# Two-block sequence model forward pass ending in a 32-expert mixture-of-experts layer

A Trainium2 kernel in Tile, and a series of changes to it. Each change is traced through the code, then its result is given.

The kernel streams weights by DMA from the sync queue, forms fp32 products on the tensor engine (many as three products of split high and low parts), and evacuates PSUM banks through the scalar and vector engines. In the last part, 16 groups of two experts run in a Python loop: `gather` collects tokens with one-hot matrices, `up`, `glu`, `act_t` and `down` run the experts, and `scatter` adds into four accumulator banks. Expert weights arrive in pages that rotate over 17 slots; slot 0 is the fixed region `page2[:, 1]`, and the other 16 are tiles with one slot per tag. A conditional block in `overflow` handles experts with more than 64 tokens, with three pages of its own. Semaphores and slot waits are generated from the tile accesses, and `load_pages` decides in code order when the next pages are requested.

## The inputs

The reference program's inputs, by name, type and shape:

~~~text
x: float32 [1, 256, 1024]
norm_mix_pre: float32 [1, 1024]
norm_mix_post: float32 [1, 1024]
norm_ffn_pre: float32 [1, 1024]
norm_ffn_post: float32 [1, 1024]
w_in: float32 [1, 1024, 3104]
conv_a: float32 [1, 3, 512]
gate_up_fwd: float32 [1, 16, 256]
gate_bias_fwd: float32 [1, 256]
gate_up_bwd: float32 [1, 16, 256]
gate_bias_bwd: float32 [1, 256]
gla_head_norm: float32 [1, 128]
w_out: float32 [1, 1024, 1024]
w_up: float32 [1, 1024, 5632]
conv_ffn: float32 [1, 3, 5632]
w_down: float32 [1, 2816, 1024]
p_2: float32 [1, 1, 256, 256]
positions_2: int32 [1, 256]
norm_mix_g_2: float32 [1, 1024]
w_in_2: float32 [1, 1024, 1448]
q_norm_g_2: float32 [1, 256]
w_uq_2: float32 [1, 256, 768]
kv_norm_g_2: float32 [1, 128]
w_ukv_2: float32 [1, 128, 1024]
conv_w_2: float32 [1, 4, 512]
conv_b_2: float32 [1, 512]
w_mq_2: float32 [1, 4, 128, 128]
w_mk_2: float32 [1, 4, 128, 128]
w_mv_2: float32 [1, 4, 128, 128]
b_igate_2: float32 [1, 4]
b_fgate_2: float32 [1, 4]
mh_norm_g_2: float32 [1, 512]
ml_skip_2: float32 [1, 512]
w_o_2: float32 [1, 1024, 1024]
norm_ffn_g_2: float32 [1, 1024]
w_router_group_2: float32 [1, 1024, 4]
b_router_group_2: float32 [1, 4]
w_router_expert_2: float32 [1, 1024, 32]
b_router_expert_2: float32 [1, 32]
w_gate_e_2: float32 [1, 32, 1024, 256]
w_up_e_2: float32 [1, 32, 1024, 256]
w_down_e_2: float32 [1, 32, 256, 1024]
norm_ple_g_2: float32 [1, 1024]
w_ple_2: float32 [1, 256, 1024]
w_ple_gate_2: float32 [1, 1024, 1024]
final_norm_g_2: float32 [1024]
~~~

## The kernel

This version passes the check below. Parts that the changes do not touch are left out, as marked.

~~~python
import math
from contextlib import ExitStack
import numpy as np
import concourse.bass as bass
import concourse.tile as tile
from concourse import mybir
FT = mybir.dt.float32
FR = mybir.dt.float32r
BF = mybir.dt.bfloat16
I32 = mybir.dt.int32
U32 = mybir.dt.uint32
AF = mybir.ActivationFunctionType
OP = mybir.AluOpType
AX = mybir.AxisListType
PSUM = bass.MemoryType.PSUM
T = 256
D = 1024
KT = 8
FF = 22
EPS = 1e-6
LAG = 2
COLS = {}
def _col_layout():
    at = 0
    for name, n in (("g_mix", 8), ("g_mix_post", 8), ("g_ffn", 8), ("g_ffn_post", 8), ("conv_a", 12),
                    ("gate_bias", 4), ("head_norm", 1), ("conv_ffn", 132), ("g_mix2", 8), ("g_q", 2),
                    ("g_kv", 1), ("conv_w", 16), ("conv_b", 4), ("mh_norm", 4), ("ml_skip", 4),
                    ("g_moe", 8), ("g_ple", 8), ("gate_if", 2), ("rope", 4), ("slot", 16)):
        COLS[name] = (at, n)
        at += n
    return at
NCOL = _col_layout()
class Act:
    SETS = {AF.Exp: "natural_log_exp_and_others", AF.Ln: "natural_log_exp_and_others", AF.Silu: "silu_and_others",
            AF.Tanh: "silu_and_others", AF.Sin: "silu_and_others"}
    def __init__(self, tc):
        self.tc, self.eng = tc, tc.nc.scalar
        self.dma_start = self.eng.dma_start
        self.now, self.users, self.load, self.block = None, [], None, None
    def order(self, later, earlier):
        self.tc.add_manual_dep(later, earlier.name, mybir.DependencyInfo(mybir.DependencyClass.NoSync,
                                                                         mybir.DependencyReason.DATA), reason="table set")
    def table(self, name):
        b = self.tc.nc.cur_bb
        if b is not self.block:
            self.block, self.users, self.load = b, [], None
        if name != self.now:
            ld = self.eng.preload_act_table_set(name).ins
            for u in self.users:
                self.order(ld, u)
            self.now, self.users, self.load = name, [], ld
# ... lines 52 to 61 left out
class Kern:
    def __init__(self, ctx, tc, I, out, dump=None):
        self.ctx, self.tc, self.I, self.out, self.dump = ctx, tc, I, out, dump
        self.nc = tc.nc
        self.V, self.A, self.PE, self.SP, self.G = self.nc.vector, Act(tc), self.nc.tensor, self.nc.sync, self.nc.gpsimd
    def col(self, name, i=0, rows=slice(None)):
        at, n = COLS[name]
        return self.cols[rows, at + i:at + i + 1]
    def copy_r(self, out, in_, scale=1.0):
        self.A.activation(out, in_, AF.Copy, scale=scale)
    def split(self, hl, src, scale=None):
        if scale is None:
            self.A.activation(hl[:, 0], src, AF.Copy)
            self.V.tensor_tensor(hl[:, 1], src, hl[:, 0].bitcast(FT), op=OP.subtract)
        else:
            self.A.activation(hl[:, 0], src, AF.Copy, scale=scale)
            self.V.scalar_tensor_tensor(hl[:, 1], src, scale, hl[:, 0].bitcast(FT), op0=OP.mult, op1=OP.subtract)
    def mm3(self, ps, wH, wL, xH, xL, first, last):
        mm = self.PE.matmul
        mm(ps, wH, xH, start=first, stop=False, skip_group_check=True)
        mm(ps, wH, xL, start=False, stop=False, skip_group_check=True)
        mm(ps, wL, xH, start=False, stop=last, skip_group_check=True)
    def mm(self, ps, lhsT, rhs, first=True, last=True):
        self.PE.matmul(ps, lhsT, rhs, start=first, stop=last, skip_group_check=True)
    def rsqrt(self, out, src):
        self.A.activation(out, src, AF.Ln, bias=self.epsc[:, 0:1])
        self.A.activation(out, out, AF.Exp, scale=-0.5)
    def acc(self, name="acc"):
        return self.pp.tile([128, 512], FT, name=name, tag="acc", bufs=4)
    def bank(self, name="mm"):
        return self.pp.tile([128, 512], FT, name=name, tag="mm", bufs=4)
    def stream_init(self, raw, hl):
        self.raw_bufs, self.hl_bufs = raw, hl
        self.pages, self.where = [], []
        self.n_load = self.n_prep = self.n_take = 0
        self.raw_t, self.hl_t = {}, {}
    def stream_add(self, dram, n_units):
        for u in range(n_units):
            if u % 2 == 0:
                self.pages.append((dram[u // 2], min(2, n_units - u)))
            self.where.append((len(self.pages) - 1, u % 2))
    def _load(self):
        j = self.n_load
        if j < len(self.pages):
            src, n = self.pages[j]
            t = self.wring.tile([128, 2048], FT, name="raw", tag="raw", bufs=self.raw_bufs)
            self.SP.dma_start(t[:, 0:n * 1024], src[:, 0:n * 1024])
            self.raw_t[j] = t
            self.n_load += 1
    def _prep(self):
# ... lines 112 to 115 left out
        hl = self.wring.tile([128, 2, 1024], FR, name="hl", tag="hl", bufs=self.hl_bufs)
# ... lines 117 to 119 left out
        if i == self.pages[pg][1] - 1:
            del self.raw_t[pg]
            while self.n_load < min(len(self.pages), pg + 1 + self.raw_bufs):
                self._load()
    def take(self):
        u = self.n_take
        while self.n_prep <= u:
            self._prep()
        self.n_take += 1
        return self.hl_t.pop(u)
    def pump(self):
        while self.n_prep < min(self.n_take + self.hl_bufs - 1, len(self.where)):
            self._prep()
    def strips(self, extra=None, bank=None):
        bank = bank or self.bank
        ps = [bank(), bank()]
        for j in range(4):
            w = self.take().rearrange("p a (k n) -> p a k n", k=2)
            for k in range(2):
# ... lines 139 to 141 left out
                for s in range(4):
                    ms = slice(s * 128, (s + 1) * 128)
                    self.mm3(ps[s // 2][:, (s % 2) * T:(s % 2 + 1) * T], w[:, 0, k, ms], w[:, 1, k, ms],
                             self.xH[:, kt], self.xL[:, kt], kt == 0 and s % 2 == 0, kt == KT - 1)
            self.pump()
        return [p.rearrange("p (a t) -> p a t", a=2) for p in ps]
    def rows_product(self, acc, hls, acts, first, last):
        for b in range(4):
            for i, (hl, a) in enumerate(zip(hls, acts)):
                for s in range(2):
                    ms = slice((2 * b + s) * 128, (2 * b + s + 1) * 128)
                    self.mm3(acc[b][:, s * T:(s + 1) * T], hl[:, 0, ms], hl[:, 1, ms], a[:, 0], a[:, 1],
                             first and i == 0 and s == 0, last and i == len(hls) - 1)
    def run(self):
        tc, nc, ctx = self.tc, self.nc, self.ctx
        self.const = ctx.enter_context(tc.tile_pool(name="const", bufs=1))
        self.pp = ctx.enter_context(tc.tile_pool(name="psum", bufs=1, space=PSUM))
        self.wring_cm = tc.tile_pool(name="wring", bufs=1, side="right")
# ... lines 160 to 165 left out
        self.lp = ctx.enter_context(tc.tile_pool(name="long", bufs=1, reuse_waits="tile"))
        with tc.tile_pool(name="b1", bufs=1) as self.b1:
            bm_cm = tc.tile_pool(name="bm", bufs=1)
# ... lines 169 to 178 left out
    def consts(self):
        nc, V, A, G = self.nc, self.V, self.A, self.G
        c = self.const
        jp = self.bm.tile([128, 128], I32, name="jp")
        G.iota(jp, pattern=[[1, 128]], base=0, channel_multiplier=-1)
        self.ident = c.tile([128, 128], FT, name="ident")
        V.tensor_scalar(self.ident, jp, 0, None, op0=OP.is_equal)
        self.ident1 = self.bm.tile([128, 128], FT, name="ident1")
        V.tensor_scalar(self.ident1, self.ident, 1.0, None, op0=OP.add)
        self.upper = c.tile([128, 128], I32, name="upper")
        V.tensor_scalar(self.upper, jp, 0, None, op0=OP.is_gt)
        self.ones = c.tile([128, 128], FT, name="ones")
        G.memset(self.ones, 1.0)
        self.onesh = c.tile([128, 128], FT, name="onesh")
        G.memset(self.onesh, 1.0 / 128)
    def mixer(self, bm_cm):
# ... lines 195 to 197 left out
        self.cols = c.tile([128, NCOL], FT, name="cols")
        xT = self.xT = c.tile([128, KT, T], FT, name="xT", tag="c8")
        lr_raw = bm.tile([128, KT, 32], FT, name="lr_raw")
        gup = bm.tile([128, 512], FT, name="gup")
# ... lines 202 to 210 left out
        self.onesD = c.tile([128, 128], FT, name="onesD")
        G.memset(self.onesD, 1.0 / D)
        self.epsc = c.tile([128, 2], FT, name="epsc")
        G.memset(self.epsc[:, 0:1], EPS)
        G.memset(self.epsc[:, 1:2], 1.0)
        xHL = self.lp.tile([128, 2, KT, T], FR, name="xHL", tag="hlA")
        sq = b1.tile([128, KT, T], FT, name="sq", tag="w8", bufs=3)
        lrw = bm.tile([128, 2, KT, 32], FR, name="lrw")
# ... lines 219 to 231 left out
        rb = bm.tile([128, T], FT, name="rb")
        rb2 = bm.tile([128, T], FT, name="rb2")
        rb_b2 = rb[:, None, :].to_broadcast([128, 2, T])
        rb2_b2 = rb2[:, None, :].to_broadcast([128, 2, T])
        lrT = bm.tile([128, T], FT, name="lrT")
        V.memset(lrT, 0.0)
        p_lr = self.acc()
        def lr(kt):
            mm3(p_lr[0:32, 0:T], lrw[:, 0, kt], lrw[:, 1, kt], xH[:, kt], xL[:, kt], kt == 0, kt == KT - 1)
# ... lines 241 to 249 left out
        q = bm.tile([128, 2, T], FT, name="q")
        k = bm.tile([128, 2, T], FT, name="k")
# ... lines 252 to 254 left out
        mn = bm.tile([128, 4, T], FT, name="mn", tag="g4", bufs=6)
        e = bm.tile([128, 4, T], FT, name="e", tag="g4", bufs=6)
        cum = bm.tile([128, 4, 2, 128], FT, name="cum", tag="g4", bufs=6)
        cm = bm.tile([128, 4, 2, 128], FT, name="cm", tag="g4", bufs=6)
        ep = bm.tile([128, 4, T], FT, name="ep", tag="g4", bufs=6)
        en = bm.tile([128, 4, T], FT, name="en", tag="g4", bufs=6)
        fac = bm.tile([128, 4], FT, name="fac")
        qd = bm.tile([128, 2, 2, T], FT, name="qd", tag="m4", bufs=5)
        kd = bm.tile([128, 2, 2, T], FT, name="kd", tag="m4", bufs=5)
        for s in range(4):
            src = ppre[s // 2][:, (s % 2) * T:(s % 2 + 1) * T]
            A.activation(e[:, s], src, AF.Abs, bias=col("gate_bias", s))
            V.tensor_scalar(mn[:, s], src, col("gate_bias", s), 0.0, op0=OP.add, op1=OP.min)
        A.activation(e, e, AF.Exp, scale=-1.0)
        A.activation(e, e, AF.Ln, bias=self.epsc[:, 1:2])
# ... lines 270 to 301 left out
        rcol = bm.tile([128, 2], FT, name="rcol")
        v = bm.tile([128, 2, 512], FT, name="v", tag="m4", bufs=5)
# ... lines 304 to 307 left out
        at = bm.tile([128, 2, 2, 2, 128], FT, name="at")
# ... lines 309 to 320 left out
        ktok = bm.tile([128, 4, 128], FT, name="ktok")
# ... lines 322 to 328 left out
        sgo = bm.tile([128, 4, T], FT, name="sgo", tag="m4", bufs=5)
        for g, pg in enumerate(self.strips()):
            V.tensor_tensor(sgo[:, 2 * g:2 * g + 2], pg, rb_b2, op=OP.mult)
        st = bm.tile([128, 4, T], FT, name="st", tag="m4", bufs=5)
# ... lines 333 to 345 left out
        yHL = self.lp.tile([128, 2, KT, T], FR, name="yHL", tag="hlB")
        cvt = lambda n: bm.tile([128, 2, T], FT, name=n, tag="cv", bufs=5)
# ... lines 348 to 364 left out
        osq = bm.tile([128, 4, T], FT, name="osq", tag="g4", bufs=6)
        ro = bm.tile([128, 4, T], FT, name="ro", tag="g4", bufs=6)
        ob = bm.tile([128, 4, T], FT, name="ob", tag="g4", bufs=6)
# ... lines 368 to 398 left out
        xHL = self.lp.tile([128, 2, KT, T], FR, name="xHL2", tag="hlA")
# ... lines 400 to 403 left out
    def boundary(self, acc, xT, g_post, g_next, xHL):
        V, A, b1, mm, col = self.V, self.A, self.b1, self.mm, self.col
        sq = b1.tile([128, KT, T], FT, name="sqy", tag="w8", bufs=3)
        y = b1.tile([128, KT, T], FT, name="yg", tag="w8", bufs=3)
# ... lines 408 to 415 left out
        r = b1.tile([128, T], FT, name="rp", tag="rp", bufs=2)
        self.rsqrt(r, ps[:, 0:T])
        rb = r[:, None].to_broadcast([128, 2, T])
        self.sq = b1.tile([128, KT, T], FT, name="sqx", tag="w8", bufs=3)
# ... lines 420 to 427 left out
    def norm_factor(self, out):
        ps = self.bank()
        for kt in range(KT):
            self.mm(ps[:, 0:T], self.onesD, self.sq[:, kt], kt == 0, kt == KT - 1)
        self.rsqrt(out, ps[:, 0:T])
    def feed_forward(self):
        V, A, b1, mm, col, tc = self.V, self.A, self.b1, self.mm, self.col, self.tc
        ff_cm = tc.tile_pool(name="ff", bufs=1, reuse_waits="tile")
        ff = ff_cm.__enter__()
        self.b2c_cm = tc.tile_pool(name="b2c", bufs=1, side="right", reuse_waits="tile")
        self.b2c = self.b2c_cm.__enter__()
        r2 = b1.tile([128, T], FT, name="rn", tag="rp", bufs=2)
        acc = [self.acc() for _ in range(4)]
        NG = FF // 2
        aHL = {}
        for n in range(NG + 1):
            if n < NG:
# ... lines 445 to 448 left out
                u = ff.tile([128, 4, T], FT, name="fu", tag="fu", bufs=2)
                w = ff.tile([128, 4, T], FT, name="fw", tag="fw", bufs=2)
# ... lines 451 to 463 left out
                aHL[n] = ff.tile([128, 2, 2, T], FR, name="aHL", tag="aHL", bufs=3)
                self.split(aHL[n], u[:, 2:4])
            if n:
                a = aHL.pop(n - 1)
                if n == NG:
                    self.rows_product(acc, [self.take(), self.take()], [a[:, :, 0], a[:, :, 1]], False, True)
                    self.pump()
                else:
                    for j in range(2):
                        self.rows_product(acc, [self.take()], [a[:, :, j]], n == 1 and j == 0, False)
                        self.pump()
            if n == 2:
# ... lines 476 to 478 left out
        self.r3 = self.b2c.tile([128, T], FT, name="r3")
        self.x2T = self.xT
        xHL = self.lp.tile([128, 2, KT, T], FR, name="x2HL", tag="hlA")
# ... lines 482 to 485 left out
    def bcast_rows(self, ap, n, rows=128):
        return bass.AP(tensor=ap.tensor, offset=ap.offset, ap=[[0, rows], [1, n]])
    def consts2(self, ff):
        V, A, G, SP, c, b2c, I, col = self.V, self.A, self.G, self.SP, self.const, self.b2c, self.I, self.col
        self.w_m = b2c.tile([128, 3, 4, 128], FT, name="w_m")
        SP.dma_start(self.w_m, I["w_m"])
        self.wr = c.tile([128, KT, 36], FT, name="wr")
        SP.dma_start(self.wr, I["w_r"])
        self.br = c.tile([128, 36], FT, name="br")
# ... lines 495 to 498 left out
        pi_ = ff.tile([128, T], I32, name="pos_i", tag="cv", bufs=3)
        G.dma_start(pi_[r], self.bcast_rows(I["pos"], T, 64))
        cs = self.cs = b2c.tile([128, T], FT, name="cs")
        G.memset(cs[0:64], 1.0)
        ang = ff.tile([128, T], FT, name="ang", tag="cv", bufs=3)
        kk = ff.tile([128, T], FT, name="kk", tag="cv", bufs=3)
# ... lines 505 to 509 left out
        for cc in (6.28125, 0.0019350051879882812, 3.0199159795074593e-07):
            V.scalar_tensor_tensor(ang[r], kk[r], -cc, ang[r], op0=OP.mult, op1=OP.add)
        V.tensor_scalar(ang[r], ang[r], col("rope", 2, r), 3.1415925, op0=OP.add, op1=OP.min)
        V.tensor_scalar(ang[r], ang[r], -3.1415925, None, op0=OP.max)
        A.activation(cs[r], ang[r], AF.Sin)
        V.tensor_scalar(cs[r], cs[r], col("rope", 3, r), None, op0=OP.mult)
        tri = self.tri = b2c.tile([128, 384], FT, name="tri")
# ... lines 517 to 520 left out
        sel = self.sel = b2c.tile([128, 4, 128], FT, name="sel")
# ... lines 522 to 524 left out
        rep = self.rep = b2c.tile([128, 64], FT, name="rep")
# ... lines 526 to 528 left out
        mrow = self.mrow = b2c.tile([128, 128], BF, name="mrow")
        mcol = self.mcol = b2c.tile([128, 2, 512], BF, name="mcol")
# ... lines 531 to 535 left out
        self.rows = b2c.tile([128, 3, T], FT, name="rows")
        G.memset(self.rows, 0.0)
    def block2(self):
        tc, nc, c = self.tc, self.nc, self.const
        V, A, G, PE, SP, I = self.V, self.A, self.G, self.PE, self.SP, self.I
        mm, mm3, col = self.mm, self.mm3, self.col
        lp = self.lp
        b2_cm = tc.tile_pool(name="b2", bufs=1, reuse_waits="tile")
# ... lines 544 to 547 left out
        rr = b2.tile([128, 2, T], FT, name="rr")
        cHL = b2.tile([128, 2, 3, T], FR, name="cHL")
        fz, iz, fe, bb, ur = [b2.tile([128, T], FT, name=n, tag="k1", bufs=5) for n in ("fz", "iz", "fe", "bb", "ur")]
        pHL = b2.tile([128, 2, 2, T], FR, name="pHL")
        xm = b2.tile([128, 4, T + 3], FT, name="xm")
        qT = b2.tile([128, 8, T], FT, name="qT")
        kT = b2.tile([128, 8, T], FT, name="kT")
        first_p = [b2.tile([128, 512], FT, name="p", tag="p", bufs=5)]
        first_pt = [b2.tile([128, 384], FT, name="pt", tag="pt", bufs=3)]
        va = b2.tile([128, 2, 512], FT, name="va")
        first_mx = [b2.tile([128, 2, 4], FT, name="mx", tag="mx", bufs=6)]
        pmi, pcq = self.strips()
        self.norm_factor(r3)
        cc = b2.tile([128, 3, T], FT, name="cc", tag="a4", bufs=2)
        csq = b2.tile([128, 3, T], FT, name="csq", tag="a4", bufs=2)
# ... lines 563 to 584 left out
        V.tensor_tensor(ur[64:128], ur[64:128], cs[64:128], op=OP.mult)
        V.tensor_scalar(fz[g], fz[g], col("gate_if", 1, g), 0.0, op0=OP.add, op1=OP.min)
        V.tensor_tensor_scan(out=bb[g], data0=fz[g], data1=fe[g], initial=0.0, op0=OP.add, op1=OP.subtract)
        V.scalar_tensor_tensor(rows[g, 0], iz[g], col("gate_if", 0, g), bb[g], op0=OP.add, op1=OP.subtract)
# ... lines 589 to 595 left out
        xc = b2.tile([128, 4, T], FT, name="xc")
        sz = b2.tile([128, 4, T], FT, name="sz")
# ... lines 598 to 635 left out
        yHL = lp.tile([128, 2, KT, T], FR, name="yHL2", tag="hlA")
        SC = 1.0 / math.sqrt(96)
        def soft(t, h0):
            n = 4 if t == 0 else 2
            ks = 128 * (t + 1)
            ps = self.bank()
# ... lines 642 to 645 left out
            mx = first_mx.pop() if first_mx else b2.tile([128, 2, 4], FT, name="mx", tag="mx", bufs=6)
            V.tensor_reduce(mx[:, 0, 0:n], pv, axis=AX.X, op=OP.max)
            V.tensor_scalar(mx[:, 0, 0:n], mx[:, 0, 0:n], -SC, None, op0=OP.mult)
            p = first_p.pop() if first_p else b2.tile([128, 512], FT, name="p", tag="p", bufs=5)
# ... lines 650 to 655 left out
        def attend(hp, p0, p1):
            po = self.acc()
            for s in range(2):
# ... lines 659 to 663 left out
                pt = first_pt.pop() if first_pt else b2.tile([128, 384], FT, name="pt", tag="pt", bufs=3)
                if s:
                    A.activation(pt, ps[:, 0:384], AF.Copy)
                else:
                    V.tensor_copy(pt, ps[:, 0:384])
                r = slice(64 * s, 64 * s + 64)
# ... lines 670 to 673 left out
        mq = b2.tile([128, 4, T], FT, name="mq", tag="a4", bufs=2)
        mk = b2.tile([128, 4, T], FT, name="mk", tag="a4", bufs=2)
        mv = b2.tile([128, 2, 4, 129], FT, name="mv")
# ... lines 677 to 687 left out
        gc = b2.tile([128, 2, 2, 4], FT, name="gc")
# ... lines 689 to 701 left out
        def ml_scores(h):
# ... lines 703 to 707 left out
            w = b2.tile([128, 384], FT, name="mw", tag="mw", bufs=2)
# ... lines 709 to 712 left out
            am = ams[h] = b2.tile([128, 384], FT, name="am", tag="am", bufs=3)
            V.scalar_tensor_tensor(am, ps[:, 0:384], 128.0 ** -0.5, w, op0=OP.mult, op1=OP.mult)
        def ml_out(hp):
            pn = [self.bank(), self.bank()]
            dn = b2.tile([128, 4], FT, name="dn", tag="dn", bufs=2)
            st = b2.tile([128, 4, 6], FT, name="bst", tag="bst", bufs=2)
            mv_ = b2.tile([128, 4, 2], FT, name="bmv", tag="bmv", bufs=2)
            vr = b2.tile([128, 4], FT, name="vr", tag="vr", bufs=2)
            hn = b2.tile([128, 2, 2, 128], FT, name="hn", tag="hn", bufs=2)
            for t in range(2):
                for i in range(2):
                    h = 2 * hp + i
                    am = ams[h]
                    parts = [(am[:, 0:128], 0)] if t == 0 else [(am[:, 128:T], 0), (am[:, T:384], 1)]
                    for j, (a, s) in enumerate(parts):
                        mm(pn[t][:, i * 129:(i + 1) * 129], a, mv[:, s, h], j == 0, j == len(parts) - 1)
# ... lines 729 to 752 left out
            o = b2.tile([128, 2, T], FT, name="mo", tag="mo")
# ... lines 754 to 776 left out
        p3 = soft(0, 4)
        attend(1, p0, p2)
        p4, p5 = soft(1, 4), soft(1, 6)
        ml_v()
        ml_scores(0)
        attend(2, p3, p4)
        ml_scores(1)
        attend(3, p3, p5)
        ml_out(0)
        ml_scores(2)
        ml_scores(3)
        ml_out(1)
        b2_cm.__exit__(None, None, None)
        self.ring = self.ctx.enter_context(tc.tile_pool(name="ring", bufs=1, reuse_waits="tile"))
        self.load_pages(1 + self.NR)
        acc = [[self.acc() for n in range(2)] for t in range(2)]
        for t in range(2):
            for kt in range(KT):
                mm(acc[t][kt // 4][:, (kt % 4) * 128:(kt % 4 + 1) * 128], x2T[:, kt, t * 128:(t + 1) * 128], self.ident,
                   kt % 4 == 0, False)
        for kts in [(kt,) for kt in range(5)] + [(5, 6, 7)]:
            hls = [self.take() for _ in kts]
            for t in range(2):
                ts = slice(t * 128, (t + 1) * 128)
                for n in range(2):
                    ns = slice(n * 512, (n + 1) * 512)
                    for hl, kt in zip(hls, kts):
                        mm3(acc[t][n], yHL[:, 0, kt, ts], yHL[:, 1, kt, ts], hl[:, 0, ns], hl[:, 1, ns], False,
                            kt == KT - 1)
            self.pump()
        self.x3_ps = acc
        self.b2c_cm.__exit__(None, None, None)
        self.wring_cm.__exit__(None, None, None)
        if self.dump == "x3":
            x3 = c.tile([128, 2, D], FT, name="x3", tag="c8")
            for t in range(2):
                for n in range(2):
                    V.tensor_copy(x3[:, t, n * 512:(n + 1) * 512], acc[t][n])
            SP.dma_start(self.out, x3)
            return
        self.moe()
    NR, NX = 11, 4
    def page_init(self):
        self.n_page = 0
        self.page2 = self.lp.tile([128, 2, 2048], FT, name="pg2", tag="hlB")
        self.pl = self.page2[:, 0].rearrange("p (t n) -> p t n", t=2)
        self.pT = self.page2[:, 0, 1536:].rearrange("p (k t) -> p k t", k=2)
        self.SP.dma_start(self.pT, self.I["pT"])
        self.todo = [(2 * g + e, j) for g in range(16) for j in range(3) for e in range(2)]
        self.epages = {}
    def page(self, src, dt=FT):
        j = self.n_page % (2 + self.NR + self.NX)
        self.n_page += 1
        if j == 0:
            if dt != FT:
                return self.page(src, dt)
            t = self.page2[:, 1]
        elif j < 1 + self.NR:
            t = self.ring.tile([128, 2048], dt, name="pg", tag=f"pg{j}")
        elif j < 1 + self.NR + self.NX:
            t = self.mp.tile([128, 2048], dt, name="px", tag=f"px{j}")
        else:
            t = self.const.tile([128, 2048], dt, name="pc", tag="c8")
        if src is not None:
            self.SP.dma_start(t, src)
        return t
    def load_pages(self, n):
        while self.todo and self.n_page < n:
            e, j = self.todo.pop(0)
            self.epages[e, j] = self.page(self.I["we"][3 * e + j])
    def rsqrt_col(self, pool, out, x, n):
        V = self.V
        yi = pool.tile([128, n], I32, name="rs_i", tag="rs_i", bufs=2)
        t = pool.tile([128, n], FT, name="rs_t", tag="rs_t", bufs=2)
        V.tensor_scalar(yi, x.bitcast(I32), 1, None, op0=OP.logical_shift_right)
        V.tensor_scalar(yi, yi, -1, 0x5f3759df, op0=OP.mult, op1=OP.add)
        y = yi.bitcast(FT)
        for i in range(3):
            V.tensor_tensor(t, y, y, op=OP.mult)
            V.scalar_tensor_tensor(t, t, -0.5, x, op0=OP.mult, op1=OP.mult)
            V.scalar_tensor_tensor(out, t, 1.5, y, op0=OP.add, op1=OP.mult)
            y = out
    def moe(self):
        tc, nc, c, lp = self.tc, self.nc, self.const, self.lp
        V, A, G, PE, SP, I = self.V, self.A, self.G, self.PE, self.SP, self.I
        mm, mm3, col = self.mm, self.mm3, self.col
        ctx = self.ctx
        mp = self.mp = ctx.enter_context(tc.tile_pool(name="moe", bufs=1, side="right", reuse_waits="tile"))
        pages, load_pages = self.epages, self.load_pages
        load_pages(1 + self.NR + self.NX)
        ic = mp.tile([128, T], FT, name="ic")
        G.iota(ic.rearrange("p (e r) -> p e r", e=4), pattern=[[256, 4], [1, 64]], base=0, channel_multiplier=0,
               allow_small_or_imprecise_dtypes=True)
        ie = mp.tile([128, 32], FT, name="ie")
        G.iota(ie, pattern=[[256, 32]], base=0, channel_multiplier=0, allow_small_or_imprecise_dtypes=True)
        ig = mp.tile([128, 8], FT, name="ig")
        G.iota(ig, pattern=[[1024, 8]], base=0, channel_multiplier=0, allow_small_or_imprecise_dtypes=True)
        rev = mp.tile([128, 32], FT, name="rev")
        G.iota(rev, pattern=[[-1, 32]], base=32, channel_multiplier=0, allow_small_or_imprecise_dtypes=True)
        upb = mp.tile([128, 128], BF, name="upb")
        V.tensor_copy(upb, self.upper)
        onb = mp.tile([128, 128], BF, name="onb")
        V.memset(onb, 1.0)
        x3 = c.tile([128, 2, D], FT, name="x3", tag="c8")
        hr = lp.tile([128, 2, 2, D], FR, name="hr", tag="hlA")
        ss = mp.tile([128, 4], FT, name="ss")
        xt = mp.tile([128, 2, KT, 128], FT, name="x3T", tag="xg", bufs=2)
        lg = mp.tile([128, 2, 36], FT, name="lg")
        rt = [mp.tile([128, 10], FT, name="rt", tag=f"rt{t}") for t in range(2)]
        oh = mp.tile([128, 2, 2, 32], FT, name="oh")
        pk = mp.tile([128, 2, 32], BF, name="pk")
        r4 = mp.tile([128, 2], FT, name="r4")
        for t in range(2):
            for n in range(2):
# ... lines 891 to 893 left out
                sqj = mp.tile([128, 512], FT, name="sqj", tag="gh", bufs=2)
# ... lines 895 to 916 left out
        cw = mp.tile([128, 5, 2], FT, name="cw")
        rk = mp.tile([128, 2, 32], FT, name="rk")
        V.tensor_tensor(rk, prk[:, 0:64].rearrange("p (t e) -> p t e", t=2), ie[:, None].to_broadcast([128, 2, 32]),
                        op=OP.add)
        jo = mp.tile([128, 2, 2, 32], FT, name="jo")
# ... lines 922 to 935 left out
        mxi = mp.tile([128, 1], I32, name="mxi")
        V.tensor_reduce(rt[0][:, 0:1], pmx[:, 0:32], axis=AX.X, op=OP.max)
        V.tensor_copy(mxi, rt[0][:, 0:1])
        cg = mp.tile([128, 2, 2, 8], FT, name="cg")
        load_pages(2 + self.NR + self.NX)
        identR = c.tile([128, 128], FR, name="identR", tag="upper")
        V.tensor_copy(identR, self.ident)
# ... lines 943 to 945 left out
        def gather_prep(b):
            gh = mp.tile([128, 2, T], FR, name="gh", tag="gh", bufs=2)
            for t in range(2):
                c0, c1 = (cg[:, n, t, b:b + 1] if b else cw[:, n, t:t + 1] for n in range(2))
                V.tensor_scalar(gh[:, t], ic, c0, None, op0=OP.is_equal)
                V.scalar_tensor_tensor(gh[:, t], ic, c1, gh[:, t].bitcast(FT), op0=OP.is_equal, op1=OP.add)
            xgs[b] = (gh, mp.tile([128, KT, T], FT, name="xg", tag="xg", bufs=2))
        def gather(b, k2):
            gh, xg = xgs[b]
            ps = self.bank()
            for k in range(2):
                kt = 2 * k2 + k
                ks = slice(kt * 128, (kt + 1) * 128)
                for t in range(2):
                    for s in range(2):
                        mm(ps[:, k * T:(k + 1) * T], hr[:, s, t, ks], gh[:, t], t + s == 0, t + s == 2)
                if k:
                    A.activation(xg[:, kt], ps[:, k * T:(k + 1) * T], AF.Copy, scale=col("g_moe", kt))
                else:
                    V.tensor_scalar(xg[:, kt], ps[:, k * T:(k + 1) * T], col("g_moe", kt), None, op0=OP.mult)
        def scatter_prep(g):
            gt = mp.tile([128, T], FR, name="gt", tag="gt", bufs=2)
            ws = mp.tile([128, 4], FT, name="wsl", tag="wsl", bufs=3)
            pid = col("slot", g)
            V.tensor_scalar(gt, rowb[:, 0], pid, None, op0=OP.is_equal)
            V.scalar_tensor_tensor(gt, rowb[:, 1], pid, gt.bitcast(FT), op0=OP.is_equal, op1=OP.add)
            jk = mp.tile([128, T], FT, name="jk", tag="jkk")
            for n in range(2):
                V.scalar_tensor_tensor(jk, rowb[:, n], pid, rowb[:, 2 + n], op0=OP.is_equal, op1=OP.mult,
                                       accum_out=ws[:, n:n + 1])
            V.tensor_tensor(ws[:, 2:3], ws[:, 0:1], ws[:, 1:2], op=OP.add)
            V.scalar_tensor_tensor(jk, gt.bitcast(FT), 1.0, rowb[:, 4], op0=OP.mult, op1=OP.mult, accum_out=ws[:, 3:4])
            gts[g] = (gt, ws[:, 2:3], ws[:, 3:4])
        ys = {}
        def up(g):
            xg = xgs[g // 2][1]
            ps = self.bank()
            for kt in range(KT):
                for e in range(2):
                    w = pages[2 * g + e, kt // 4].rearrange("p (k n) -> p k n", k=4)
                    s0 = (g % 2) * 128 + 64 * e
                    mm(ps[64 * e:64 * e + 64], xg[:, kt, s0:s0 + 64], w[:, kt % 4], kt == 0, kt == KT - 1)
            return ps
        def glu(g, ps):
            a = mp.tile([128, T], FT, name="ea", tag="ea")
            A.activation(a, ps[:, 0:T], AF.Silu, scale=gts[g][2])
            V.scalar_tensor_tensor(a, ps[:, T:2 * T], gts[g][2], a, op0=OP.mult, op1=OP.mult)
            return a
        def act_t(a):
            ps = self.bank()
            for f in range(2):
                PE.transpose(ps[:, f * 128:(f + 1) * 128], a[:, f * 128:(f + 1) * 128], self.ident)
            at = mp.tile([128, 2, 128], FT, name="eat", tag="eat")
            V.tensor_copy(at, ps[:, 0:T].rearrange("p (f s) -> p f s", f=2))
            return at
        def down(g, at):
            gt, ws = gts[g][:2]
            yh = mp.tile([128, 2, D], FR, name="yh", tag="yh", bufs=1)
            for n in range(2):
                ps = self.bank()
                ns = slice(n * 512, (n + 1) * 512)
                for f in range(2):
                    for e in range(2):
                        w = pages[2 * g + e, 2].rearrange("p (f n) -> p f n", f=2)
                        mm(ps[64 * e:64 * e + 64], at[:, f, 64 * e:64 * e + 64], w[:, f, ns], f == 0, f == 1)
                A.activation(yh[:, 0, ns], ps, AF.Copy, scale=ws)
                V.scalar_tensor_tensor(yh[:, 1, ns], ps, ws, yh[:, 0, ns].bitcast(FT), op0=OP.mult, op1=OP.subtract)
            ys[g] = yh
        def scatter(g):
            gt, yh = gts.pop(g)[0], ys.pop(g)
            for t in range(2):
                for n in range(2):
                    for s in range(2):
                        mm(acc[t][n], gt[:, t * 128:(t + 1) * 128], yh[:, s, n * 512:(n + 1) * 512], False,
                           g == 15 and s == 1)
        gather_prep(0)
        for k2 in range(4):
            gather(0, k2)
        V.tensor_tensor(cg, cw[:, 0:2, :, None].to_broadcast([128, 2, 2, 8]),
                        ig[:, None, None].to_broadcast([128, 2, 2, 8]), op=OP.subtract)
        pu = up(0)
        rowb = mp.tile([128, 5, T], FT, name="rowb", tag="rowb")
        dg = mp.tile([128, 2, 5, 128], FT, name="dg", tag="yh")
        pr = [self.bank(), self.bank()]
        for t in range(2):
            V.tensor_tensor(dg[:, t], self.ident[:, None].to_broadcast([128, 5, 128]),
                            cw[:, :, t, None].to_broadcast([128, 5, 128]), op=OP.mult)
            mm(pr[0], self.ones, dg[:, t, 0:4].rearrange("p n k -> p (n k)"))
            A.activation(rowb[:, 0:4, t * 128:(t + 1) * 128], pr[0].rearrange("p (n k) -> p n k", n=4), AF.Copy)
            if t == 0:
                pr[0] = self.bank()
            mm(pr[1][:, t * 128:(t + 1) * 128], self.ones, dg[:, t, 4])
        A.activation(rowb[:, 4], pr[1][:, 0:T], AF.Copy)
        for t in range(2):
            for n in range(2):
                for s in range(2):
                    mm(acc[t][n], identR, hr[:, s, t, n * 512:(n + 1) * 512], s == 0, False)
        scatter_prep(0)
        for g in range(16):
            b = g // 2 + 1
            if g % 2 == 0 and b < 8:
                gather_prep(b)
            a = glu(g, up(g) if g else pu)
            if g and g != 12:
                scatter(g - 1)
            if b < 8:
                gather(b, 2 * (g % 2))
            at = act_t(a)
            if b < 8:
                gather(b, 2 * (g % 2) + 1)
            down(g, at)
            if g == 11:
                scatter(11)
                self.overflow(acc, hr, cw, rowb, mxi)
            if g < 15:
                scatter_prep(g + 1)
            load_pages(6 * g + 6 + 2 + self.NR + self.NX + (3 if g >= 11 else 0))
        wpg = [self.page(I["wpg"][j]) for j in range(4)]
        scatter(15)
        self.tail(acc, wpg)
    def route(self, t, lg, rt, oh, pk, rev):
        V, mp = self.V, self.mp
        gl = lg[:, 32:36]
        eq = mp.tile([128, 36], FT, name="eq", tag="eq", bufs=2)
        lm = mp.tile([128, 32], FT, name="lm", tag="lm", bufs=2)
        V.tensor_reduce(rt[:, 0:1], gl, axis=AX.X, op=OP.max)
        V.scalar_tensor_tensor(eq[:, 32:36], gl, rt[:, 0:1], rev[:, 0:4], op0=OP.is_equal, op1=OP.mult)
        V.tensor_reduce(rt[:, 9:10], eq[:, 32:36], axis=AX.X, op=OP.max)
        V.tensor_scalar(eq[:, 32:36], eq[:, 32:36], rt[:, 9:10], 1.0, op0=OP.is_equal, op1=OP.subtract)
        V.scalar_tensor_tensor(lm.rearrange("p (g e) -> p g e", g=4), eq[:, 32:36, None].to_broadcast([128, 4, 8]), 1e30,
                               lg[:, 0:32].rearrange("p (g e) -> p g e", g=4), op0=OP.mult, op1=OP.add)
        for n in range(2):
            m = rt[:, 1 + n:2 + n]
            V.tensor_reduce(m, lm, axis=AX.X, op=OP.max)
            V.scalar_tensor_tensor(eq[:, 0:32], lm, m, rev, op0=OP.is_equal, op1=OP.mult)
            V.tensor_reduce(rt[:, 9:10], eq[:, 0:32], axis=AX.X, op=OP.max)
            V.tensor_scalar(oh[:, n], eq[:, 0:32], rt[:, 9:10], None, op0=OP.is_equal)
            if n == 0:
                V.scalar_tensor_tensor(lm, oh[:, 0], -3e30, lm, op0=OP.mult, op1=OP.add)
        V.tensor_tensor(pk, oh[:, 0], oh[:, 1], op=OP.add)
        V.tensor_tensor(rt[:, 3:4], rt[:, 2:3], rt[:, 1:2], op=OP.subtract)
        V.tensor_scalar(rt[:, 4:8], gl, rt[:, 0:1], None, op0=OP.subtract)
    def overflow(self, acc, hr, cw, rowb, mxi):
        tc, nc, mp = self.tc, self.nc, self.mp
        V, A, G, PE, SP, I = self.V, self.A, self.G, self.PE, self.SP, self.I
        mm, col = self.mm, self.col
        NS = 96
        most = nc.values_load(mxi[0:1, 0:1], min_val=0, max_val=T)
        pg = [self.page(None) for _ in range(3)]
        with tc.If(most > 64):
            ids = self.const.tile([128, 2 * NS + 2], FT, name="ids", tag="wr")
            G.iota(ids[:, 0:2 * NS], pattern=[[1, 2 * NS]], base=64, channel_multiplier=0,
                   allow_small_or_imprecise_dtypes=True)
            G.iota(ids[:, 2 * NS:], pattern=[[NS, 2]], base=64, channel_multiplier=1, allow_small_or_imprecise_dtypes=True)
            with tc.For_i(0, 32, 1) as e:
                for j in range(3):
                    SP.dma_start(pg[j], I["we"][bass.ds(e * 3 + j, 1)].rearrange("o p n -> p (o n)"))
                gh = mp.tile([128, 2, 2 * NS], FR, name="gho", tag="gh", bufs=2)
                for t in range(2):
                    V.tensor_scalar(gh[:, t], ids[:, 0:2 * NS], cw[:, 0, t:t + 1], None, op0=OP.is_equal)
                    V.scalar_tensor_tensor(gh[:, t], ids[:, 0:2 * NS], cw[:, 1, t:t + 1], gh[:, t].bitcast(FT),
                                           op0=OP.is_equal, op1=OP.add)
                xg = mp.tile([128, KT, 2 * NS], FT, name="xgo", tag="xg", bufs=2)
                for kt in range(KT):
                    ps = self.bank()
# ... lines 1111 to 1115 left out
                for q in range(2):
# ... lines 1117 to 1120 left out
                    gt = mp.tile([128, T], FR, name="gto", tag="gt", bufs=2)
                    jk = mp.tile([128, T], FT, name="jko", tag="jkk")
                    ws = mp.tile([128, 4], FT, name="wso", tag="wsl", bufs=3)
# ... lines 1124 to 1132 left out
                    a = mp.tile([128, T], FT, name="eao", tag="ea")
# ... lines 1134 to 1138 left out
                    at = mp.tile([128, 2, NS], FT, name="eato", tag="eat")
                    V.tensor_copy(at, pt[:, 0:2 * NS].rearrange("p (f s) -> p f s", f=2))
                    yh = mp.tile([128, 2, D], FR, name="yho", tag="yh", bufs=1)
# ... lines 1142 to 1156 left out
    def tail(self, acc, wpg):
        lp, mp = self.lp, self.mp
        V, A, PE, SP, I = self.V, self.A, self.PE, self.SP, self.I
        gf = mp.tile([128, D], FT, name="gf", tag="xg", bufs=2)
        SP.dma_start(gf, self.bcast_rows(I["g_final"], D))
        hls = []
        for kt in range(KT):
            hl = self.page(None, FR).rearrange("p (a n) -> p a n", a=2)
            self.split(hl, wpg[kt // 2][:, (kt % 2) * 1024:(kt % 2 + 1) * 1024], self.col("g_ple", kt))
            hls.append(hl)
        x4 = self.page(None).rearrange("p (t n) -> p t n", t=2)
        if self.dump == "x4":
            for t in range(2):
                for n in range(2):
                    V.tensor_copy(x4[:, t, n * 512:(n + 1) * 512], acc[t][n])
            SP.dma_start(self.out, x4)
            return
        xHL = lp.tile([128, 2, 2, KT * 128], FR, name="x4HL", tag="hlA")
        sqj = mp.tile([128, 512], FT, name="sqk", tag="gh", bufs=2)
        ss = mp.tile([128, 4], FT, name="ss5")
        r5 = mp.tile([128, 2], FT, name="r5")
        for t in range(2):
            for n in range(2):
                ns = slice(n * 512, (n + 1) * 512)
                V.tensor_copy(x4[:, t, ns], acc[t][n])
                A.activation(sqj, acc[t][n], AF.Square, accum_out=ss[:, 2 * t + n:2 * t + n + 1])
                ps = self.bank()
                for k in range(4):
                    kt = 4 * n + k
                    PE.transpose(ps[:, k * 128:(k + 1) * 128], x4[:, t, kt * 128:(kt + 1) * 128], self.ident)
                self.split(xHL[:, :, t, ns], ps)
            s1 = ss[:, 2 * t:2 * t + 1]
            V.tensor_tensor(s1, s1, ss[:, 2 * t + 1:2 * t + 2], op=OP.add)
            V.tensor_scalar(s1, s1, 4.0 / D, 4 * EPS, op0=OP.mult, op1=OP.add)
            self.rsqrt_col(mp, r5[:, t:t + 1], s1, 1)
        out = mp.tile([128, 2, D], FT, name="fo", tag="yh")
        s6 = mp.tile([128, 4], FT, name="s6")
        r6 = mp.tile([128, 2], FT, name="r6")
        for t in range(2):
            for n in range(2):
                ns = slice(n * 512, (n + 1) * 512)
                ps = self.bank()
                for kt in range(KT):
                    ks = slice(kt * 128, (kt + 1) * 128)
                    self.mm3(ps, xHL[:, 0, t, ks], xHL[:, 1, t, ks], hls[kt][:, 0, ns], hls[kt][:, 1, ns], kt == 0,
                             kt == KT - 1)
                th = mp.tile([128, 512], FT, name="th", tag="gh", bufs=2)
                A.activation(th, ps, AF.Tanh, scale=r5[:, t:t + 1])
                V.scalar_tensor_tensor(th, th, 1.0, self.pl[:, t, ns], op0=OP.add, op1=OP.mult)
                V.tensor_tensor(x4[:, t, ns], x4[:, t, ns], th, op=OP.add)
                A.activation(th, x4[:, t, ns], AF.Square, accum_out=s6[:, 2 * t + n:2 * t + n + 1])
            s1 = s6[:, 2 * t:2 * t + 1]
            V.tensor_tensor(s1, s1, s6[:, 2 * t + 1:2 * t + 2], op=OP.add)
            V.tensor_scalar(s1, s1, 1.0 / D, EPS, op0=OP.mult, op1=OP.add)
            self.rsqrt_col(mp, r6[:, t:t + 1], s1, 1)
            for n in range(2):
                ns = slice(n * 512, (n + 1) * 512)
                V.scalar_tensor_tensor(out[:, t, ns], x4[:, t, ns], r6[:, t:t + 1], gf[:, ns], op0=OP.mult, op1=OP.mult)
                SP.dma_start(self.out[:, t, ns], out[:, t, ns])
def _strip(w, cols):
    k = w.shape[0] // 128
    return w[:, cols].reshape(k, 128, -1).transpose(1, 0, 2)
def _unit(a):
    return np.ascontiguousarray(a).reshape(128, 1024)
def _pages(units):
    assert len(units) % 2 == 0
    u = np.stack(units).reshape(len(units) // 2, 2, 128, 1024).transpose(0, 2, 1, 3)
    return np.ascontiguousarray(u).reshape(len(units) // 2, 128, 2048)
def layout(x):
    f = np.float32
    g = {k: np.asarray(v) for k, v in x.items()}
    A = {}
    A["xT"] = np.ascontiguousarray(g["x"][0].T.reshape(8, 128, T).transpose(1, 0, 2))
    cols = np.zeros((128, NCOL), f)
    def put(name, a):
        at, n = COLS[name]
        a = np.asarray(a, f)
        cols[:a.shape[1], at:at + n] = a.reshape(n, -1).T
# ... lines 1235 to 1256 left out
    cols[64:128, at] = np.tile(inv, 4)
# ... lines 1258 to 1269 left out
    A["w_lr"] = np.ascontiguousarray(_strip(w_in, ar(3072, 3104)))
    up = np.zeros((32, 512), f)
    up[0:16, 0:256] = g["gate_up_fwd"][0]
    up[16:32, 256:512] = g["gate_up_bwd"][0]
    A["gate_up"] = up
    units = []
    def four(w, starts):
        c4 = _strip(w, np.concatenate([ar(at, at + 128) for at in starts]))
        units.extend(_unit(c4[:, 2 * j:2 * j + 2]) for j in range(4))
# ... lines 1279 to 1332 left out
def kernel(**inputs):
# ... lines 1334 to 1337 left out
    aps = {k: nc.dram_tensor("in_" + k, a.shape, mybir.dt.from_np(a.dtype), kind="ExternalInput").ap()
           for k, a in arrays.items()}
    out = nc.dram_tensor("out", (128, 2, D), FT, kind="ExternalOutput").ap()
# ... lines 1341 to 1347 left out
~~~

## The check

Each version is built for the chip and then run in the instruction-level simulator with its race detector on. The run must end, and the outputs must be finite and agree with the reference within bounds. A version can fail by a data race (a PSUM bank conflict among them), a semaphore race, a deadlock, NaN or inf, wrong values, a read of memory that it has not written, or a refusal by the build. The simulator fills memory that was never written with NaN and refuses most reads of bytes that still belong to an earlier tile. Tile gives a tile its slot at its first write; tiles of one tag take their slots in the order in which the code first writes them, while other ready work may be reordered; a deadlock over slots is found when the kernel is built.

## Change 1, to the kernel above

This one passes the check and is taken as given; some later changes start from it.

~~~diff
--- before.py
+++ after.py
@@ -822,7 +822,11 @@
         self.pl = self.page2[:, 0].rearrange("p (t n) -> p t n", t=2)
         self.pT = self.page2[:, 0, 1536:].rearrange("p (k t) -> p k t", k=2)
         self.SP.dma_start(self.pT, self.I["pT"])
-        self.todo = [(2 * g + e, j) for g in range(16) for j in range(3) for e in range(2)]
+        self.todo = []
+        for g in range(17):
+            a = [(2 * g + e, j) for j in range(2) for e in range(2) if g < 16]
+            b = [(2 * g - 2 + e, 2) for e in range(2) if g]
+            self.todo += b + a if g == 12 else a + b
         self.epages = {}
     def page(self, src, dt=FT):
         j = self.n_page % (2 + self.NR + self.NX)
@@ -1045,21 +1049,26 @@
             b = g // 2 + 1
             if g % 2 == 0 and b < 8:
                 gather_prep(b)
-            a = glu(g, up(g) if g else pu)
+            a = glu(g, pu)
             if g and g != 12:
                 scatter(g - 1)
             if b < 8:
                 gather(b, 2 * (g % 2))
-            at = act_t(a)
-            if b < 8:
                 gather(b, 2 * (g % 2) + 1)
+            if g:
+                at = act_t(a)
+            if g < 15 and g != 11:
+                pu = up(g + 1)
+            if g == 0:
+                at = act_t(a)
             down(g, at)
             if g == 11:
                 scatter(11)
                 self.overflow(acc, hr, cw, rowb, mxi)
+                pu = up(12)
             if g < 15:
                 scatter_prep(g + 1)
-            load_pages(6 * g + 6 + 2 + self.NR + self.NX + (3 if g >= 11 else 0))
+            load_pages(min(96, 6 * g + 10 - (g == 10)) + 2 + self.NR + self.NX + (3 if g >= 11 else 0))
         wpg = [self.page(I["wpg"][j]) for j in range(4)]
         scatter(15)
         self.tail(acc, wpg)
~~~

## Change 2, on top of change 1

~~~diff
--- before.py
+++ after.py
@@ -1049,7 +1049,7 @@
             b = g // 2 + 1
             if g % 2 == 0 and b < 8:
                 gather_prep(b)
-            a = glu(g, pu)
+            a = glu(g, up(g) if g else pu)
             if g and g != 12:
                 scatter(g - 1)
             if b < 8:
~~~

The change makes `glu` take a fresh `up(g)` in each iteration after the first, while the early `up(g + 1)` still runs and fills `pu`. Two things are to be checked: whether the four `mm` banks keep rotating when `pu` has no reader, and whether the pages that `up(g)` reads still own their slots after the preceding `load_pages` call.

For g from 1 to 13, apart from 11 where `overflow` adds its own, an iteration first-writes seven banks on four `mm` slots: `up(g)`, two in `gather`, one in `act_t`, the second `up`, two in `down`. After `glu(0, pu)` the bank in `pu` has no reader, so its release waits only for its own 16 matmuls. The banks keep rotating.

Slots 1 to 16 hold separate tiles, and a second read only delays the page that follows. Slot 0 is `t = self.page2[:, 1]`, one region in which a read returns what the code wrote there last. Page 17 lies there; index 17 of `todo` is (7, 0). The early `up(3)` reads it at g = 2. Then `load_pages` at g = 2 counts 22 + 17 = 39 and so requests page 34, slot 0 again, holding (12, 0).

At g = 3 the fresh `up(3)` reads `pages[7, 0]` and gets expert 12's weights for `kt` 0 to 3. The read is properly ordered after the DMA, so nothing races. Likewise page 51, (15, 2), replaces (12, 0) at g = 5, before the fresh `up(6)`. Experts 7 and 12 are computed from foreign weights, and the output is wrong.

Verdict: it gives wrong values.

Result: the version gave wrong values.

~~~text
output 0 (1, 256, 1024): relative error 2.644e-01 (under 2e-2 is asked for); farthest at (0, 139, 1023): 1.8645251989364624 for -3.1768743991851807
~~~

## Change 3, on top of change 1

~~~diff
--- before.py
+++ after.py
@@ -1065,10 +1065,9 @@
             if g == 11:
                 scatter(11)
                 self.overflow(acc, hr, cw, rowb, mxi)
-                pu = up(12)
             if g < 15:
                 scatter_prep(g + 1)
-            load_pages(min(96, 6 * g + 10 - (g == 10)) + 2 + self.NR + self.NX + (3 if g >= 11 else 0))
+            load_pages(min(96, 6 * g + 10) + 2 + self.NR + self.NX + (3 if g >= 11 else 0))
         wpg = [self.page(I["wpg"][j]) for j in range(4)]
         scatter(15)
         self.tail(acc, wpg)
~~~

The change removes `pu = up(12)` after `overflow` and drops the one-page reduction in the `load_pages` count at `g == 10`. Two things are to be checked: whether the bank that `glu(12, pu)` reads is still held and contains group 12's products, and whether the three pages taken by `overflow` fall on slots whose earlier pages have no later reader.

At g = 10 `pu = up(g + 1)` fills a bank with group 11's products. At g = 11 the test `g != 11` skips the early call and no `up(12)` remains, so `glu(12, pu)` reads that same bank a second time and the bank stays held across `overflow`. Three of four `mm` slots are left. The block calls `self.bank()` in `for kt in range(KT)`, eight tiles, so its body uses all four and cannot start with three.

Only `glu(12, pu)` can release the bank. It writes a tile of tag `ea`, which has one slot, and the block's `eao` has the same tag and precedes it in the code. The block waits for the bank, the bank for `glu(12, pu)`, and that for the block.

For the pages, `load_pages` at g = 10 now stops after page 86, and `overflow` takes 87 to 89 over 70 to 72. `down(11)` has read 70 and 71; page 72, (24, 0), has no reader at all. That place holds. The stale products in `pu` are a second fault, but it would show only in a run, and the build stops first on the deadlock.

Verdict: it deadlocks.

Result: the version deadlocked.

~~~text
DeadlockException: Deadlock detected!
Tile mm_6042 (needed by I-6017, BassTileConditionalBlock from kernel.py::1103) is waiting for a slot of tag 'mm' (without tag= or offset=, a tile's tag is its name) of pool 'psum' (bufs=4); only 1 of that tag's slots is held (by mm_5887), but this control-flow block can't start until as many are free as its body uses.
Tile pg_6196 (needed by I-6197, InstDMACopy from kernel.py::845) is waiting for a slot of tag 'pg8' of pool 'ring' (bufs=1); all of that tag's slots are held by pg_5833.
Tile pg_6198 (needed by I-6199, InstDMACopy from kernel.py::845) is waiting for a slot of tag 'pg9' of pool 'ring' (bufs=1); all of that tag's slots are held by pg_5835.
[cut]
~~~

## Change 4, on top of change 1

~~~diff
--- before.py
+++ after.py
@@ -822,11 +822,7 @@
         self.pl = self.page2[:, 0].rearrange("p (t n) -> p t n", t=2)
         self.pT = self.page2[:, 0, 1536:].rearrange("p (k t) -> p k t", k=2)
         self.SP.dma_start(self.pT, self.I["pT"])
-        self.todo = []
-        for g in range(17):
-            a = [(2 * g + e, j) for j in range(2) for e in range(2) if g < 16]
-            b = [(2 * g - 2 + e, 2) for e in range(2) if g]
-            self.todo += b + a if g == 12 else a + b
+        self.todo = [(2 * g + e, j) for g in range(16) for j in range(3) for e in range(2)]
         self.epages = {}
     def page(self, src, dt=FT):
         j = self.n_page % (2 + self.NR + self.NX)
~~~

The change returns `todo` to the plain per-group order, four `up` pages then two `down` pages, and keeps the early `up(g + 1)` and the `load_pages` counts. Two things are to be checked: whether each `load_pages` call reuses only slots whose pages have already had their last read, and whether the three pages taken by `overflow` avoid the pages that `up(12)` reads afterwards.

In the plain order group g owns pages 6g to 6g + 5. `up(g + 1)` and `down(g)` stand above `load_pages`, so pages through 6g + 9 have been read; through g = 9 the call ends at 6g + 26, exactly 17 later. On slot 0, where code order alone counts, pages 17, 34, 51, 68 and 85 come at g = 0, 2, 5, 7 and 10, after `up(0)`, `down(2)`, `down(5)`, `up(8)` and `up(11)`. From g = 11 the count adds 3: pages 93 to 95 ask for the slots of 76 to 78, which `down(12)` and `up(13)` still read. Those are slots 8 to 10, separate tiles, so the loads wait, and neither reader needs the new pages.

At g = 10 the count is 69 + 17 = 86, so `overflow` takes pages 86, 87 and 88 on slots 1 to 3. Their predecessors are 69, (23, 1), read by `up(11)` at g = 10, and 70 and 71, read by `down(11)` just above. `up(12)` reads 72 to 75 on slots 4 to 7. Nothing after the block holds a page slot that it needs, so it can start.

Verdict: it passes the check.

Result: the version passed the check.

## Change 5, on top of change 4

~~~diff
--- before.py
+++ after.py
@@ -822,7 +822,10 @@
         self.pl = self.page2[:, 0].rearrange("p (t n) -> p t n", t=2)
         self.pT = self.page2[:, 0, 1536:].rearrange("p (k t) -> p k t", k=2)
         self.SP.dma_start(self.pT, self.I["pT"])
-        self.todo = [(2 * g + e, j) for g in range(16) for j in range(3) for e in range(2)]
+        self.todo = []
+        for g in range(17):
+            self.todo += [(2 * g + e, j) for j in range(2) for e in range(2) if g < 16]
+            self.todo += [(2 * g - 2 + e, 2) for e in range(2) if g]
         self.epages = {}
     def page(self, src, dt=FT):
         j = self.n_page % (2 + self.NR + self.NX)
~~~

The change builds `todo` with each group's two `down` pages placed after the next group's four `up` pages, uniformly for all groups. Two things are to be checked: whether the three pages that `overflow` takes at `g == 11` reuse only slots with no read still to come, and whether each `load_pages` count matches the pages already consumed in this order.

In this order group 11's `up` pages are 64 to 67 and group 10's `down` pages 68 and 69. Then come group 12's `up` pages, 70 to 73, and only after them group 11's `down` pages, 74 and 75. The count at g = 10 is 69 + 17 = 86, so `overflow` takes pages 86, 87 and 88 on slots 1 to 3, over 69, 70 and 71. Page 69 was read by `down(10)`. Pages 70 and 71 are (24, 0) and (25, 0), and their reader is `pu = up(12)`, below `overflow`.

The block writes its pages inside `with tc.If(most > 64)`, so it cannot start until `pg2` is free. `pg2` is freed by `up(12)`. `up(12)` writes an `mm` bank, and the block's own `self.bank()` tiles come first in that tag. The block waits for `pg2`, `pg2` for `up(12)`, and `up(12)` for the block.

The counts themselves fit: 6g + 10 pages are consumed after each g through 11, and the 3 added from g = 11 only make loads on separate tiles wait. The deadlock at the block decides.

Verdict: it deadlocks.

Result: the version deadlocked.

~~~text
DeadlockException: Deadlock detected!
Tile pg_6013 (needed by I-6015, BassTileConditionalBlock from kernel.py::1103) is waiting for a slot of tag 'pg2' of pool 'ring' (bufs=1); all of that tag's slots are held by pg_5742.
Tile pg_6205 (needed by I-6206, InstDMACopy from kernel.py::844) is waiting for a slot of tag 'pg4' of pool 'ring' (bufs=1); all of that tag's slots are held by pg_5746.
Tile pg_6207 (needed by I-6208, InstDMACopy from kernel.py::844) is waiting for a slot of tag 'pg5' of pool 'ring' (bufs=1); all of that tag's slots are held by pg_5748.
Tile pg_6213 (needed by I-6214, InstDMACopy from kernel.py::844) is waiting for a slot of tag 'pg8' of pool 'ring' (bufs=1); all of that tag's slots are held by pg_5833.
[cut]
~~~

## Change 6, on top of change 1

~~~diff
--- before.py
+++ after.py
@@ -1057,7 +1057,7 @@
                 gather(b, 2 * (g % 2) + 1)
             if g:
                 at = act_t(a)
-            if g < 15 and g != 11:
+            if g < 15:
                 pu = up(g + 1)
             if g == 0:
                 at = act_t(a)
~~~

The change lets the early `up(g + 1)` run at `g == 11` as well, so `up(12)` is issued both before `down(11)` and after `overflow`. Two things are to be checked: whether the first `up(12)` bank, which no `glu` reads, is released to the `mm` rotation, and whether group 12's pages and `xgs[6]` keep their slots until the second `up(12)` has read them.

At g = 11 `glu(g, pu)` reads the bank of `up(11)` first. The early `up(12)` then fills another `mm` bank, and `pu = up(12)` after `overflow` rebinds the name, so no `glu` ever reads the early bank. A tile's release depends on its accessors, and here these are 16 matmuls, all before the block. The two banks of `down(11)` are read inside `down`. All four banks can therefore be free when the block starts, and the second `up(12)` takes a bank after it for `glu(12, pu)`.

Group 12's pages are 72 to 75 on slots 4 to 7. `overflow` takes 86 to 88 on slots 1 to 3, and pages 89 to 92, which follow on slots 4 to 7, are requested by `load_pages` below the second `up(12)`. None of the four lies on slot 0. `xgs[6]` is complete before the early call, since `gather(6, 2)` and `gather(6, 3)` stand above it. Tag `xg` has two slots: the block's `xgo` takes that of `xgs[5]`, last read by `up(11)` at g = 10, and `xgs[6]` keeps its own. The second `up(12)` reads the same operands as the first.

Verdict: it passes the check.

Result: the version passed the check.
